# A change to a kernel

A Trainium2 kernel in Tile for eight cores. Each change is traced through the code before it is run; then its result is given, and at the end why.

## The inputs

From the reference program:

~~~python
D_MODEL = 1024
BATCH = 1
SEQ = 512
DEPTH = 1
MIX = D_MODEL // 2
GM_CHUNK = 128
GM_GROUPS = 4
GM_GW = MIX // GM_GROUPS
CONV_WIDTH = 4
LRU_BLOCKS = 8
LRU_BW = MIX // LRU_BLOCKS
LRU_C = 8.0
N_HEADS = 8
HEAD_DIM = MIX // N_HEADS
N_KV = 2
HPG = N_HEADS // N_KV
CMP_LEN = 32
CMP_STRIDE = 16
SLC_LEN = 64
SLC_TOPN = 8
WIN = 512
Q_BLOCK = 128
NSA_Q = N_HEADS * HEAD_DIM
NSA_KV = N_KV * HEAD_DIM
POOL_WINDOWS = (2, 4, 8, 16)
POOL_GROUPS = len(POOL_WINDOWS)
POOL_GW = MIX // POOL_GROUPS
N_BRANCH = 4
N_GROUPS = 4
EXPERTS_PER_GROUP = 4
N_EXPERTS = N_GROUPS * EXPERTS_PER_GROUP
EXPERT_TOPK = 2
D_EXPERT = D_MODEL // 2
EPS = 1e-6
NEG_INF = -1e30
FORCE_SCORE = 1e6
IN_SPLITS = (MIX, MIX, MIX, MIX, NSA_Q, 6 * NSA_KV, 3 * N_HEADS, MIX, N_BRANCH * D_MODEL)
N_IN = sum(IN_SPLITS)
kernel_name = 'hybrid_gated_mixers_hier_moe'
_gather_bg = jax.vmap(jax.vmap(_gather_blocks))
~~~

The reference program's inputs, by name, type and shape, before any split over the cores:

~~~text
x: bfloat16 [1, 512, 1024]
norm1_g: bfloat16 [1, 1024]
w_in: bfloat16 [1, 1024, 7960]
gm_norm_g: bfloat16 [1, 512]
gm_ws: bfloat16 [1, 4, 128, 128]
gm_b: bfloat16 [1, 4, 128]
conv_w: bfloat16 [1, 4, 512]
conv_b: bfloat16 [1, 512]
lru_wa: bfloat16 [1, 8, 64, 64]
lru_ba: bfloat16 [1, 512]
lru_wx: bfloat16 [1, 8, 64, 64]
lru_bx: bfloat16 [1, 512]
lru_lambda: bfloat16 [1, 512]
cmp_pe: bfloat16 [1, 2, 32, 64]
cmp_w1: bfloat16 [1, 2, 2, 2048, 64]
cmp_w2: bfloat16 [1, 2, 2, 64, 64]
pool_w: bfloat16 [1, 4, 128, 128]
pool_scale: bfloat16 [1, 512]
w_branch: bfloat16 [1, 4, 512, 1024]
w_out: bfloat16 [1, 1024, 1024]
norm2_g: bfloat16 [1, 1024]
router_w_group: bfloat16 [1, 1024, 4]
router_b_group: bfloat16 [1, 4]
router_w_expert: bfloat16 [1, 1024, 16]
router_b_expert: bfloat16 [1, 16]
moe_w_gate: bfloat16 [1, 16, 1024, 512]
moe_w_up: bfloat16 [1, 16, 1024, 512]
moe_w_down: bfloat16 [1, 16, 512, 1024]
final_norm_g: bfloat16 [1024]
~~~

## The kernel

This version passes the check below. Parts that the changes do not touch are left out, as marked.

~~~python
import ml_dtypes
import numpy as np
import concourse.bass as bass
from concourse import mybir
BF = mybir.dt.bfloat16
F16 = mybir.dt.float16
F32 = mybir.dt.float32
ACT = mybir.ActivationFunctionType
ALU = mybir.AluOpType
X = mybir.AxisListType.X
ALL = ("core_a", "core_b", "hbm")
QUAD = ("core_a", "core_b")
GROUPS = [list(range(8))]
EPS = 1e-6
NEG = -1e30
OFF = 1000.0
def input_shard_spec():
    return {
        "x": (None, ALL, None),
        "gm_norm_g": (None, ALL),
        "gm_ws": (None, QUAD, None, None),
        "gm_b": (None, QUAD, None),
# ... lines 23 to 35 left out
def const_tables():
    i = np.arange(128)
    eye = (i[:, None] == i[None, :]).astype(np.float32)
    diag = np.where(i[None, :] <= i[:, None], 0.0, NEG)
    t = (np.arange(4)[None, :, None] * 128 + i[:, None, None])
    n = np.arange(32)[None, None, :]
    cmask = np.where((16 * n + 31 <= t) & (n < 31), 0.0, NEG).reshape(128, 128)
    before = (i[:, None] < i[None, :]).astype(np.float32)
    upto = (i[:, None] <= i[None, :]).astype(np.float32)
    cb = np.concatenate([eye, diag, cmask, before, np.ones((128, 128)), upto], 1)
    iota = np.broadcast_to(i[None, :] - OFF, (128, 128))
    ch = np.concatenate([eye, iota], 1)
    pair = (i[:, None] % 64 == i[None, :] % 64).astype(np.float32)
    valid = (t[:, :, 0] >= 31).astype(np.float32)
    cf = np.concatenate([pair, valid], 1)
    pools = []
    for w in (2, 4, 8, 16):
        s, tt = i[:, None], i[None, :]
        inside = (s <= tt) & (s > tt - w)
        first = inside / np.minimum(tt + 1, w) - eye
        later = inside / w - eye
        corner = (s - 128 > tt - w) / w
        pools.append(np.concatenate([first, later, corner], 1))
    return (
        cb.astype(ml_dtypes.bfloat16),
        ch.astype(np.float16),
        cf.astype(np.float32),
        np.stack(pools).astype(np.float16),
    )
def kernel(tc, ins, outs):
    nc = tc.nc
    V, A, P, G, S = nc.vector, nc.scalar, nc.tensor, nc.gpsimd, nc.sync
    ins = {k: v[:] for k, v in ins.items()}
# ... lines 69 to 74 left out
    ET = mybir.EngineType
    SYNC = mybir.DependencyInfo(mybir.DependencyClass.Sync, mybir.DependencyReason.DATA)
# ... lines 77 to 79 left out
    ):
        def st(name, shape, dt, tag=None):
            return sb.tile(shape, dt, name=name, tag=tag or name)
        pending, issued = [], []
        def queue(dst, src):
            pending.append((dst, src))
        def pump(n, after=None, depth=800):
            for _ in range(min(n, len(pending))):
                dst, src = pending.pop(0)
                size = 1
                for d in dst.shape:
                    size *= d
                d = S.dma_start(out=dst, in_=src)
                if after is not None:
                    tc.add_manual_dep(d.ins, after.ins.name, SYNC, reason="pace the weight loads")
                ahead = size / 512
                for kb, prev in reversed(issued):
                    ahead += kb
                    if ahead > depth:
                        tc.add_manual_dep(d.ins, prev.ins.name, SYNC, reason="pace the weight loads")
                        break
                issued.append((size / 512, d))
        psp = tc.psum_pool(name="ps", bufs=1)
        psp_pool = psp.__enter__()
        def pt_(tag, shape, dt=F32):
            return psp_pool.tile(shape, dt, name="ps" + tag, tag=tag, bufs={"s": 4, "t": 1, "o": 1, "b": 2}[tag])
        x_sb = st("x_sb", [128, 512], BF)
        for h in range(2):
            S.dma_start(out=x_sb[64 * h : 64 * h + 64], in_=ins["x"][0, :, 512 * h : 512 * h + 512])
        pid = S.partition_id()
        cb = st("cb", [128, 768], BF)
        ch = st("ch", [128, 256], F16)
        cf = st("cf", [128, 132], F32)
        idb, dmask, cmask = cb[:, 0:128], cb[:, 128:256], cb[:, 256:384]
        before, ones, upto = cb[:, 384:512], cb[:, 512:640], cb[:, 640:768]
        idh, iota = ch[:, 0:128], ch[:, 128:256]
        pair, valid = cf[:, 0:128], cf[:, 128:132]
        idf = st("idf", [128, 128], F32)
        hc = st("hc", [128, 5], F32)
        V.memset(hc[:, 0:1], -0.5)
        V.memset(hc[:, 1:2], EPS)
        V.memset(hc[:, 2:4], 1.0)
        V.memset(hc[:, 4:5], EPS / 256)
        nhalf, epsc, epsu = hc[:, 0:1], hc[:, 1:2], hc[:, 4:5]
        A.activation(out=hc[:, 3:4], in_=hc[:, 2:3], func=ACT.Sqrt)
        A.dma_start(out=cf[:], in_=t_cf[:, :])
        def gain(name, src, eng):
            g = st(name, [128, 512], BF)
            for h in range(2):
                eng.dma_start(
                    out=g[64 * h : 64 * h + 64], in_=src[:, 512 * h : 512 * h + 512].to_broadcast([64, 512])
                )
            return g
        g1 = gain("g1", ins["norm1_g"], A)
        A.dma_start(out=ch[:], in_=t_ch[:, :])
        hi = slice(64, 128)
        rec = st("rec", [128, 515], F16)
        hid = st("hid", [128, 32], F16)
        vcD = st("vcD", [128, 4, 64], F16)
        prm = st("prm", [10, 128], BF)
        G.memset(rec[hi, 0:3], 0.0)
        G.memset(hid[:, 31:32], 0.0)
        G.memset(prm[:], 0.0)
        G.memset(vcD[:], 0.0)
        w1 = st("w1", [128, 32, 128], BF)
        V.memset(w1[0:64, :, 64:128], 0.0)
        V.memset(w1[64:128, :, 0:64], 0.0)
        win = ins["w_in"][0].rearrange("(k p) n -> p k n", p=128)
        wT = st("wT", [128, 8, 4, 2, 64], BF)
        wM = st("wM", [128, 8, 324], BF)
        wmg = st("wmg", [128, 8, 4, 128], BF)
        kvg = S.snap((pid // 4) * 64)
        c64 = S.snap(pid * 64)
        c128 = S.snap(pid * 128)
        def wload(dst, base, var, n):
            queue(dst, win[:, :, bass.ds(var + base, n)])
        wload(wT[:, :, 1, 0], 2048, c64, 64)
        wload(wT[:, :, 1, 1], 1536, c64, 64)
        wload(wT[:, :, 2, 0], 2560 + 256, kvg, 64)
        wload(wT[:, :, 2, 1], 2560 + 512, kvg, 64)
        pump(4, depth=9999)
        queue(cb[:], t_cb[:, :])
# ... lines 162 to 184 left out
        pw = st("pw", [128, 64], BF)
        queue(pw[:], ins["pool_w"][0, 0])
        gb = st("gb", [64, 128], BF)
        queue(gb[:], ins["gm_b"][0].to_broadcast([64, 128]))
        for n in (3, 1, 0, 2):
            wload(wmg[:, :, n], 3864 + 1024 * n, c128, 128)
        wb = st("wb", [128, 4, 4, 128], BF)
        for n in (3, 1, 0, 2):
            queue(wb[:, n], ins["w_branch"][0, n].rearrange("(p q) d -> p q d", q=4))
        n_mix = len(pending)
        wo = st("wo", [128, 8, 1024], BF)
        wov = ins["w_out"][0].rearrange("(k p) d -> p k d", p=128)
        for k in range(8):
            queue(wo[:, k : k + 1], wov[:, k : k + 1])
        n_out = len(pending) - n_mix
        g2 = st("g2", [128, 512], BF)
        g3 = st("g3", [128, 512], BF)
        for g, src in ((g2, ins["norm2_g"]), (g3, ins["final_norm_g"].unsqueeze(0))):
            for h in range(2):
                queue(g[64 * h : 64 * h + 64], src[:, 512 * h : 512 * h + 512].to_broadcast([64, 512]))
        wr = st("wr", [128, 8, 20], BF)
        queue(wr[:, :, 0:4], ins["router_w_group"][0].rearrange("(k p) g -> p k g", p=128))
        queue(wr[:, :, 4:20], ins["router_w_expert"][0].rearrange("(k p) g -> p k g", p=128))
        br = st("br", [64, 20], BF)
        queue(br[:, 0:4], ins["router_b_group"].to_broadcast([64, 4]))
        queue(br[:, 4:20], ins["router_b_expert"].to_broadcast([64, 16]))
        n_small = len(pending) - n_mix - n_out
        wg = st("wg", [128, 2, 8, 512], BF)
        wu = st("wu", [128, 2, 8, 512], BF)
# ... lines 214 to 216 left out
        for e in range(2):
            for w, nm in ((wg, "moe_w_gate"), (wu, "moe_w_up")):
                v = ins[nm][0, ev[e]].rearrange("o (k p) f -> p (o k) f", p=128)
                for k in range(0, 8, 2):
                    queue(w[:, e, k : k + 2], v[:, k : k + 2])
        for e in range(2):
            v = ins["moe_w_down"][0, ev[e]].rearrange("o (k p) f -> p (o k) f", p=128)
            for k in range(4):
                queue(wd[:, e, k : k + 1], v[:, k : k + 1])
        def rms(srcs, tag, tot, scale=1.0, hidden=None, up=1.0):
            sq = st("sq" + tag, [128, 512], F32, "sq")
            ss = st("ss" + tag, [128, len(srcs)], F32)
            w = 512 // len(srcs)
            for j, src in enumerate(srcs):
                A.activation(
                    out=sq[:, w * j : w * j + w], in_=src, func=ACT.Square, scale=scale, accum_out=ss[:, j : j + 1]
                )
            for j in range(len(srcs)):
                P.matmul(tot[:], pair, ss[:, j : j + 1], start=j == 0, stop=j == len(srcs) - 1)
            if hidden:
                hidden()
            rs = st("rs" + tag, [128, 2], F32)
            A.activation(out=rs[:, 0:1], in_=tot[:], func=ACT.Sqrt, scale=1.0 / 1024 / up**2, bias=epsc if up == 1.0 else epsu)
            V.reciprocal(rs[:, 1:2], rs[:, 0:1])
            return rs[:, 1:2]
        hn = st("hn", [128, 512], F16)
        rs1 = rms([x_sb[:]], "1", pt_("s", [128, 1]))
        V.scalar_tensor_tensor(hn[:], x_sb[:], rs1, g1[:], ALU.mult, ALU.mult)
        hp = pt_("s", [128, 4, 128], F16)
        for k in range(4):
            P.transpose(hp[:, k], hn[:, 128 * k : 128 * k + 128], idh)
        hT = st("hT", [128, 8, 64], F16)
        for j, nm in enumerate(("conv_b", "lru_ba", "lru_bx", "lru_lambda")):
            A.dma_start(out=prm[4 + j : 5 + j, 64:128], in_=ins[nm])
        A.dma_start(out=prm[0:4, 64:128], in_=ins["conv_w"][0])
        A.dma_start(out=prm[8:9, 0:64], in_=ins["gm_norm_g"])
        A.dma_start(out=prm[9:10, 0:64], in_=ins["pool_scale"])
        A.activation(out=hc[:, 3:4], in_=hc[:, 2:3], func=ACT.Softplus)
# ... lines 255 to 257 left out
        H = st("H", [128, 8, 8, 64], F16)
        with tc.collective(replica_groups=GROUPS, shared_outs=[H[:]], sems=2) as cc:
# ... lines 260 to 266 left out
            for j in range(2):
                cc.wait_inc(cc.sems[j], incs[j], acquire=[H[:, 4 * j : 4 * j + 4]])
        Hk = [H[:, k].rearrange("p r t -> p (r t)") for k in range(8)]
        warm = pt_("t", [128, 256])
        for k in range(14):
            P.matmul(warm[:], idh, ch[:], start=True, stop=True)
        pump(n_mix, after=ready)
        def proj(j, p=None, ks=range(8)):
            p = p or pt_("b", [128, 512])
            for k in ks:
                P.matmul(p[:], wT[:, k, j].rearrange("p a b -> p (a b)"), Hk[k], start=k == 0, stop=k == 7)
            return p
# ... lines 279 to 283 left out
        V.tensor_copy(out=qT[64:128], in_=qT[0:64])
        A.copy(out=rec[hi, 3:515], in_=pB[hi])
# ... lines 286 to 288 left out
        V.tensor_copy(out=lf[:], in_=prp[:])
        lb = st("lb", [128, 5], F32)
        V.tensor_scalar(lb[hi, 0:2], lf[hi, 5:7], 0.5, None, ALU.mult)
        A.activation(out=lb[hi, 2:3], in_=lf[hi, 7:8], func=ACT.Softplus, scale=-1.0)
# ... lines 293 to 300 left out
        A.activation(out=hc[:, 3:4], in_=hc[:, 2:3], func=ACT.Exp)
        proj(2, pC, range(4, 8))
        kT = st("kT", [128, 512], F16)
        V.tensor_copy(out=kT[:], in_=pC[:])
# ... lines 305 to 309 left out
        M = st("M", [128, 4, 324], F16)
        sS, pr, pT = {}, {}, {}
        def scores(i):
            n = 128 * (i + 1)
            sS[i] = [pt_("s", [128, 512]) for a in range(2)]
            for a in range(2):
                lo = slice(64 * a, 64 * a + 64)
                P.matmul(
                    sS[i][a][:, 0:n], qT[lo, 128 * i : n], kT[lo, 0:n], start=True, stop=False, skip_group_check=True
                )
            for a in range(2):
                P.matmul(sS[i][a][:, n - 128 : n], idb, dmask, start=False, stop=True, skip_group_check=True)
            for a in range(2):
                V.tensor_reduce(nmx[:, i, a : a + 1], sS[i][a][:, 0:n], X, ALU.max, negate=True)
        def expo(i):
            n = 128 * (i + 1)
            pr[i] = [sb.tile([128, 512], F16, name="pr%d" % a, bufs=2) for a in range(2)]
            for a in range(2):
                A.activation(
                    out=pr[i][a][:, 0:n], in_=sS[i][a][:, 0:n], func=ACT.Exp, bias=nmx[:, i, a : a + 1],
                    accum_out=rsum[:, i, 1 + a : 2 + a],
                )
        def gates(i):
            A.activation(out=gt[:, i], in_=M[:, i, 320:323], func=ACT.Tanh, scale=0.5)
        def weigh(i):
            n = 128 * (i + 1)
            V.reciprocal(coef[:, i, 1:3], rsum[:, i, 1:3])
            V.scalar_tensor_tensor(coef[:, i, 1:3], gt[:, i, 1:3], 1.0, coef[:, i, 1:3], ALU.add, ALU.mult)
            for a in range(2):
                V.tensor_scalar(pr[i][a][:, 0:n], pr[i][a][:, 0:n], coef[:, i, 1 + a : 2 + a], None, ALU.mult)
        def flip(i, eng):
            tp = pt_("t", [128, 2, 4, 128], F16)
            for a in range(2):
                for j in range(i + 1):
                    P.transpose(tp[:, a, j], pr[i][a][:, 128 * j : 128 * j + 128], idh)
            pT[i] = sb.tile([128, 2, 4, 128], F16, name="pT", bufs=2)
            (A.copy if eng is A else V.tensor_copy)(out=pT[i][:, :, 0 : i + 1], in_=tp[:, :, 0 : i + 1])
        P.matmul(yT[:], vcD[:, 0], Hk[0], start=True, stop=False, skip_group_check=True)
        def pv(i):
            for a in range(2):
                for j in range(i + 1):
                    P.matmul(
                        yT[:, 128 * i : 128 * i + 128], M[:, j, 64 * a : 64 * a + 64], pT[i][:, a, j],
                        start=False, stop=False, skip_group_check=True,
                    )
        def tokens(i, eng):
            p = pt_("b", [128, 324])
            for k in range(8):
                P.matmul(p[:, 0:323], Hk[k][:, 128 * i : 128 * i + 128], wM[:, k, 0:323], start=k == 0, stop=k == 7)
            (A.copy if eng is A else V.tensor_copy)(out=M[:, i, 0:323], in_=p[:, 0:323])
        tg = [st("tg%d" % n, [128, 512], F16) for n in range(4)]
        gate_ps = {}
        def branch_gate(n, tag="b", act=True):
            p = pt_(tag, [128, 512])
            for k in range(8):
                P.matmul(p[:], wmg[:, k, n], Hk[k], start=k == 0, stop=k == 7)
            gate_ps[n] = p
            if act:
                gate_tanh(n)
        def gate_tanh(n):
            A.activation(out=tg[n][:], in_=gate_ps[n][:], func=ACT.Tanh, scale=0.5)
        xcp = pt_("b", [128, 512])
# ... lines 372 to 374 left out
        A.activation(out=xc[hi], in_=xcp[hi], func=ACT.Identity, bias=lf[hi, 4:5])
# ... lines 376 to 381 left out
        P.matmul(rp[hi], wax[hi, 0], xc[hi], start=True, stop=True)
        P.matmul(ip[hi], wax[hi, 1], xc[hi], start=True, stop=True)
        tr, ti = st("tr", [128, 512], F32), st("ti", [128, 512], F32)
        A.activation(out=tr[hi], in_=rp[hi], func=ACT.Tanh, bias=lb[hi, 0:1], scale=0.5)
        A.activation(out=ti[hi], in_=ip[hi], func=ACT.Tanh, bias=lb[hi, 1:2], scale=0.5)
# ... lines 387 to 395 left out
        A.activation(out=la[hi], in_=tr[hi], func=ACT.Exp, bias=lb[hi, 3:4], scale=lb[hi, 3:4])
        A.activation(out=lt[hi], in_=tr[hi], func=ACT.Tanh, bias=lb[hi, 4:5], scale=lb[hi, 4:5])
        a2 = st("a2", [128, 512], F32)
# ... lines 399 to 411 left out
        pDv = pD[:].rearrange("p (n l) -> p n l", l=16)
        A.copy(out=kc[:, 0, 0:31], in_=pDv[:, 0:31])
        V.tensor_copy(out=kc[:, 1, 0:31], in_=pDv[:, 1:32])
        pv(1)
        flip(2, V)
        wsp = pt_("s", [128, 128], BF)
        P.transpose(wsp[:], ws[:], idb)
        wsT = st("wsT", [128, 128], BF)
        pep = pt_("s", [128, 32], BF)
        P.transpose(pep[:], per[:].rearrange("l c d -> l (c d)"), idb[0:32, 0:32])
        V.tensor_copy(out=kc[:, :, 31], in_=pep[:].rearrange("p (j l) -> p j l", j=2))
        V.tensor_tensor(wsT[:], wsp[:], upto, ALU.mult)
        V.tensor_copy(out=idf[:], in_=idh)
        tokens(3, V)
        pv(2)
        A.activation(out=a2[hi], in_=a2[hi], func=ACT.Sqrt)
        hq = pt_("s", [128, 512])
        for l in range(32):
            P.matmul(hq[:, 0:32], w1[:, l], kc[:, l // 16, :, l % 16], start=l == 0, stop=l == 31)
        pA = proj(0)
        hb = st("hb", [128, 1], F32)
        V.tensor_copy(out=hb[:], in_=hq[:, 31:32])
        A.activation(out=hid[:, 0:31], in_=hq[:, 0:31], func=ACT.Gelu_apprx_tanh, bias=hb[:])
# ... lines 435 to 437 left out
        A.activation(out=vg[:], in_=M[:, :, 128:192], func=ACT.Gelu_apprx_tanh)
# ... lines 439 to 450 left out
        V.tensor_copy(out=hid4[64:128], in_=hid[64:128].unsqueeze(1).to_broadcast([64, 4, 32]))
        V.tensor_copy(out=kcT[:], in_=kcp[0:64, 0:32])
# ... lines 453 to 461 left out
        with tc.collective(replica_groups=GROUPS, shared_outs=[vsa[:]], sems=1) as cc:
            inc = cc.remote_dma_broadcast_einops(vsa[:], vss[:], remote_sem=cc.sems[0], repeat="R p f -> S p R f")
            cc.wait_inc(cc.sems[0], inc, acquire=[vsa[:]])
        V.scalar_tensor_tensor(ti[hi], a2[hi], 0.5, ti[hi], ALU.mult, ALU.mult)
        pd = st("pd", [128, 512], F16)
        V.tensor_copy(out=pd[:], in_=pdp[:])
        ug = st("ug", [128, 512], F16)
        A.activation(out=ug[:], in_=pA[:], func=ACT.Gelu_apprx_tanh)
# ... lines 470 to 484 left out
        A.activation(out=cpr[:], in_=csb[:], func=ACT.Exp)
# ... lines 486 to 508 left out
        V.tensor_copy(out=cpt[:], in_=cptp[:])
# ... lines 510 to 518 left out
        def branch(n, tag, first=False, final=False):
            p = pt_(tag, [128, 512])
            for q in range(4):
                P.matmul(p[:], wb[:, n, q], Y[n][:, q], start=q == 0, stop=q == 3)
            if first:
                V.scalar_tensor_tensor(acc[:], tg[n][:], 1.0, p[:], ALU.add, ALU.mult)
            else:
                prod = sb.tile([128, 512], F32, name="prod", bufs=2)
                V.scalar_tensor_tensor(prod[:], tg[n][:], 1.0, p[:], ALU.add, ALU.mult)
                dst = mrg[:].rearrange("p s t -> p (s t)") if final else acc[:]
                last.append(V.tensor_tensor(dst, acc[:], prod[:], ALU.add))
        pump(n_out + n_small)
        pump(3)
        Y = [st("Y%d" % n, [128, 4, 512], F16) for n in range(4)]
        with tc.collective(replica_groups=GROUPS, shared_outs=[y[:] for y in Y], sems=4) as cc:
            incs = {}
            def send_y(n, src):
                incs[n] = cc.remote_dma_broadcast_einops(
                    Y[n][:], src, remote_sem=cc.sems[n], repeat="R (p q) f -> S (R p) q f", sizes=dict(q=4)
                )
# ... lines 539 to 545 left out
            V.scalar_tensor_tensor(
                mx[:], mxp[:].rearrange("p (i t) -> p i t", i=4), gmn,
                gb[:].unsqueeze(1).to_broadcast([64, 4, 128]), ALU.mult, ALU.add,
            )
            mixed = V.tensor_tensor(yab[0:64], mx[:].rearrange("p i t -> p (i t)"), ug[0:64], ALU.mult)
            send_y(0, yab[0:64])
            for n in (3, 1, 2, 0):
                cc.wait_inc(cc.sems[n], incs[n], acquire=[Y[n][:]])
        pump(5, after=mixed)
        branch(3, "b", first=True)
        branch(1, "b")
        branch_gate(0, "s")
        branch(2, "s")
        branch(0, "b", final=True)
        A.activation(out=hc[:, 3:4], in_=hc[:, 2:3], func=ACT.Sqrt)
        psp.__exit__(None, None, None)
        psp = tc.psum_pool(name="ps2", bufs=8, reuse_waits="tile")
        psp_pool = psp.__enter__()
        def ps(shape, dt=F32):
            return psp_pool.tile(shape, dt, name="psb", tag="b")
        def keep_warm(n):
            w = ps([128, 256])
            for _ in range(n):
                P.matmul(w[:], idh, ch[:], start=True, stop=True)
        MT = st("MT", [128, 8, 64], F16)
        with tc.collective(replica_groups=GROUPS, shared_outs=[MT[:]], sems=1) as cc:
            inc = cc.remote_dma_broadcast_einops(MT[:], mrg[:], remote_sem=cc.sems[0], rearrange="R p S f -> S p R f")
            cc.wait_inc(cc.sems[0], inc, acquire=[MT[:]])
        keep_warm(14)
        po = ps([128, 512])
        for h in range(2):
            r = slice(64 * h, 64 * h + 64)
            for rep in range(2):
                P.matmul(po[r], idb[r, r], x_sb[r], start=rep == 0, stop=False, skip_group_check=True)
        for k in range(8):
            for h in range(2):
                P.matmul(
                    po[64 * h : 64 * h + 64], MT[:, k], wo[:, k, 512 * h : 512 * h + 512],
                    start=False, stop=k == 7, skip_group_check=True,
                )
        pump(4, after=last[-1])
        hg = st("hg", [128, 512], F16)
        rs2 = rms([po[:]], "2", ps([128, 1]), 0.5, hidden=lambda: V.scalar_tensor_tensor(hg[:], po[:], 0.5 / 16, g2[:], ALU.mult, ALU.mult), up=16.0)
        A.activation(out=hc[:, 3:4], in_=hc[:, 2:3], func=ACT.Exp)
        tn = st("tn", [128, 512], F16)
        V.tensor_scalar(tn[:], hg[:], rs2, None, ALU.mult)
        T = st("T", [128, 4, 2, 512], F16, "wmg")
        C = st("C", [128, 4, 2], F32)
        taken = st("taken", [128, 4, 16], BF)
        with tc.collective(replica_groups=GROUPS, shared_outs=[T[:], C[:], taken[:]], sems=3) as cc:
            inc = 0
            for h in range(2):
                inc += cc.remote_dma_broadcast_einops(
                    T[:, :, h], tn[64 * h : 64 * h + 64], remote_sem=cc.sems[0],
                    repeat="R (p q) f -> S (R p) q f", sizes=dict(q=4),
                )
            ttp = ps([128, 4, 128], F16)
            for k in range(4):
                P.transpose(ttp[:, k], hg[:, 128 * k : 128 * k + 128], idh)
            tt = st("tt", [128, 4, 2, 64], F16)
            V.tensor_copy(out=tt[:].rearrange("p k h t -> p (k h t)"), in_=ttp[:].rearrange("p k t -> p (k t)"))
# ... lines 607 to 628 left out
            V.tensor_scalar(r1[:, 5:6], r1[:, 4:5], 1.0, r1[:, 2:3], ALU.add, ALU.mult)
            V.tensor_scalar(cm2[:], em[:], top[:, 1:2], r1[:, 4:5], ALU.is_equal, ALU.mult)
            V.reciprocal(r1[:, 6:7], r1[:, 5:6])
            V.tensor_tensor(cmb[:], cmb[:], cm2[:], ALU.add)
            gone = V.tensor_scalar(cmb[:], cmb[:], r1[:, 6:7], None, ALU.mult)
            inc2 = cc.remote_dma_broadcast_einops(
                C[:], cmb[:], remote_sem=cc.sems[1], rearrange="R (p q) (S e) -> S (R p) q e", sizes=dict(q=4, e=2)
            )
            picks = st("picks", [64, 16], BF)
            V.tensor_scalar(picks[:], cmb[:], 0.0, None, ALU.is_gt)
            inc3 = cc.remote_dma_broadcast_einops(
                taken[:], picks[:], remote_sem=cc.sems[2], repeat="R (p q) e -> S (R p) q e", sizes=dict(q=4)
            )
            cc.wait_inc(cc.sems[0], inc, acquire=[T[:]])
            cc.wait_inc(cc.sems[1], inc2, acquire=[C[:]])
            cc.wait_inc(cc.sems[2], inc3, acquire=[taken[:]])
        h2 = st("h2", [128, 512], F32, "a2")
        V.tensor_scalar(h2[:], po[:], 0.5, None, ALU.mult)
        pump(99, after=gone)
        keep_warm(18)
        msk = st("msk", [128, 4, 2], BF)
        V.tensor_scalar(msk[:], C[:], 0.0, None, ALU.is_gt)
        cw16 = st("cw16", [128, 4, 2], F16)
        pos = ps([128, 4, 2])
        P.matmul(
            pos[:].rearrange("p q e -> p (q e)"), before, msk[:].rearrange("p q e -> p (q e)"),
            start=True, stop=False, skip_group_check=True,
        )
        for j in range(3):
            P.matmul(
                pos[:, j + 1 : 4], ones, msk[:, j : j + 1].to_broadcast([128, 3 - j, 2]),
                start=False, stop=j == 2, skip_group_check=True,
            )
        pm = st("pm", [128, 4, 2], F16)
        V.scalar_tensor_tensor(pm[:], msk[:], -OFF, pos[:], ALU.mult, ALU.add)
        sel = st("sel", [128, 4, 2, 128], F16, "la")
        V.tensor_tensor(
            sel[:].rearrange("p q e s -> p (q e) s"), iota.unsqueeze(1).to_broadcast([128, 8, 128]),
            pm[:].rearrange("p q e -> p (q e)").unsqueeze(2).to_broadcast([128, 8, 128]), ALU.is_equal,
        )
        V.tensor_copy(out=cw16[:], in_=C[:])
        XT = st("XT", [128, 8, 2, 128], F16, "Y0")
        for k2 in range(4):
            p = ps([128, 2, 256])
            for kk in range(2):
                k = 2 * k2 + kk
                for q in range(4):
                    P.matmul(
                        p[:, kk], T[:, q, k // 4, 128 * (k % 4) : 128 * (k % 4) + 128],
                        sel[:, q].rearrange("p e s -> p (e s)"), start=q == 0, stop=q == 3,
                    )
            (V.tensor_copy if k2 % 2 else A.copy)(
                out=XT[:, 2 * k2 : 2 * k2 + 2].rearrange("p k e s -> p k (e s)"), in_=p[:]
            )
        selT = st("selT", [128, 2, 4, 128], F16, "tr")
        wsl = st("wsl", [128, 2], F32)
        wsp2 = ps([128, 2])
        for e in range(2):
            p = ps([128, 4, 128], F16)
# ... lines 688 to 695 left out
        cnt = st("cnt", [1, 1], mybir.dt.int32)
# ... lines 697 to 699 left out
        for e in range(2):
            pg, pu = ps([128, 4, 128]), ps([128, 4, 128])
            for f in range(4):
                for k in range(8):
                    P.matmul(pg[:, f], wg[:, e, k, 128 * f : 128 * f + 128], XT[:, k, e], start=k == 0, stop=k == 7)
            for f in range(4):
                for k in range(8):
                    P.matmul(pu[:, f], wu[:, e, k, 128 * f : 128 * f + 128], XT[:, k, e], start=k == 0, stop=k == 7)
            sg = sb.tile([128, 4, 128], F32, name="sg", bufs=2)
            A.activation(out=sg[:], in_=pg[:], func=ACT.Tanh, scale=0.5)
            V.scalar_tensor_tensor(sg[:], sg[:], 1.0, pg[:], ALU.add, ALU.mult)
            V.tensor_tensor(hd[:, e], sg[:], pu[:], ALU.mult)
        for e in range(2):
            for h in range(2):
                p = ps([128, 512])
                for f in range(4):
                    P.matmul(p[:], hd[:, e, f], wd[:, e, f, 512 * h : 512 * h + 512], start=f == 0, stop=f == 3)
                if h:
                    V.tensor_scalar(o[:, e, h], p[:], wsl[:, e : e + 1], None, ALU.mult)
                else:
                    A.mul(o[:, e, h], p[:], wsl[:, e : e + 1])
        O = st("O", [128, 2, 8, 256], BF, "H")
        op = [st("op%d" % c, [128, 2, 4, 256], BF, "Y%d" % (2 + c)) for c in range(2)]
        def overflow():
            full = ps([128, 4, 16])
            P.matmul(
                full[:].rearrange("p q e -> p (q e)"), before, taken[:].rearrange("p q e -> p (q e)"),
                start=True, stop=False, skip_group_check=True,
            )
            for j in range(3):
                P.matmul(
                    full[:, j + 1 : 4], ones, taken[:, j : j + 1].to_broadcast([128, 3 - j, 16]),
                    start=False, stop=j == 2, skip_group_check=True,
                )
            late = st("late", [128, 4, 16], BF)
            V.tensor_scalar(late[:], full[:], 128.0, None, ALU.is_ge)
            S.dma_start(out=lated[:, :].rearrange("(p q) e -> p q e", q=4), in_=late[:])
            mine = st("mine", [64, 16], BF)
            S.dma_start(out=mine[:], in_=lated[bass.ds(S.snap(pid * 64), 64), :])
            V.scalar_tensor_tensor(cmb[:], cmb[:], 0.5, mine[:], ALU.mult, ALU.mult)
            tnp = ps([128, 4, 128], F16)
            for k in range(4):
                P.transpose(tnp[:, k], tn[:, 128 * k : 128 * k + 128], idh)
            V.tensor_copy(out=tt[:].rearrange("p k h t -> p k (h t)"), in_=tnp[:])
            with tc.For_i(0, 16, 1) as e:
                for w, nm in ((wg, "moe_w_gate"), (wu, "moe_w_up"), (wd, "moe_w_down")):
                    S.dma_start(out=w[:, 0], in_=ins[nm][0, bass.ds(e, 1)].rearrange("o (k p) f -> p (o k) f", p=128))
                pg, pu = ps([64, 512]), ps([64, 512])
                for p, w in ((pg, wg), (pu, wu)):
                    for k in range(8):
                        P.matmul(p[:], tt[:, k % 4, k // 4], w[:, 0, k], start=k == 0, stop=k == 7)
                sg = st("sgo", [64, 512], F32, "sq")
                A.activation(out=sg[:], in_=pg[:], func=ACT.Tanh, scale=0.5)
                V.scalar_tensor_tensor(sg[:], sg[:], 1.0, pg[:], ALU.add, ALU.mult)
                V.tensor_tensor(sg[:], sg[:], pu[:], ALU.mult)
                ho = st("ho", [64, 512], BF, "tg0")
                V.tensor_scalar(ho[:], sg[:], cmb[:, 0:1], None, ALU.mult)
                V.tensor_copy(out=cm2[:, 0:15], in_=cmb[:, 1:16])
                V.tensor_copy(out=cmb[:, 0:15], in_=cm2[:, 0:15])
                hop = ps([128, 4, 64], BF)
                for f in range(4):
                    P.transpose(hop[:, f], ho[:, 128 * f : 128 * f + 128], idb[0:64, 0:64])
                hoT = st("hoT", [128, 4, 64], BF, "tg1")
                V.tensor_copy(out=hoT[:], in_=hop[:])
                p = ps([128, 512])
                for h in range(2):
                    for f in range(4):
                        P.matmul(
                            p[64 * h : 64 * h + 64], hoT[:, f], wd[:, 0, f, 512 * h : 512 * h + 512],
                            start=f == 0, stop=f == 3, skip_group_check=True,
                        )
                V.tensor_tensor(h2[:], h2[:], p[:], ALU.add)
        lated = nc.dram_tensor("lated", [512, 16], BF)
        with tc.collective(replica_groups=GROUPS, shared_outs=[O[:]], sems=2) as cc:
            incs = []
            for c in range(2):
                for q in range(4):
                    p = ps([128, 2, 256])
                    for h in range(2):
                        for e in range(2):
                            P.matmul(
                                p[:, h], selT[:, e, q], o[:, e, h, 256 * c : 256 * c + 256], start=e == 0, stop=e == 1
                            )
                    (V.tensor_copy if q % 2 else A.copy)(out=op[c][:, :, q], in_=p[:])
                incs.append(
                    sum(
                        cc.remote_dma_broadcast_einops(
                            O[64 * h : 64 * h + 64, c], op[c][:, h], remote_sem=cc.sems[c],
                            rearrange="R (S p) q f -> S (p q) R f",
                        )
                        for h in range(2)
                    )
                )
            most = nc.values_load(cnt[0:1, 0:1], min_val=0, max_val=512)
            with tc.If(most > 128):
                overflow()
            A.activation(out=hc[:, 3:4], in_=hc[:, 2:3], func=ACT.Sqrt)
            sums = []
            for c in range(2):
                p = ps([128, 256])
                P.matmul(p[:], idf, h2[:, 256 * c : 256 * c + 256], start=True, stop=False, skip_group_check=True)
                sums.append(p)
            fg = st("fg", [128, 2, 256], BF)
            def gained(c):
                V.tensor_tensor(fg[:, c], sums[c][:], g3[:, 256 * c : 256 * c + 256], ALU.mult)
            for c in range(2):
                cc.wait_inc(cc.sems[c], incs[c], acquire=[O[:, c]])
                for r in range(8):
                    P.matmul(sums[c][:], idb, O[:, c, r], start=False, stop=r == 7, skip_group_check=True)
                if c == 0:
                    gained(0)
        rs3 = rms([p[:] for p in sums], "3", ps([128, 1]), hidden=lambda: gained(1))
        F = st("F", [128, 2, 4, 2, 256], BF, "wT")
        rsq = st("rsq", [128, 4, 1], F32)
        with tc.collective(replica_groups=GROUPS, shared_outs=[F[:], rsq[:]], sems=3) as cc:
            incs = [
                sum(
                    cc.remote_dma_broadcast_einops(
                        F[:, c, :, h], fg[64 * h : 64 * h + 64, c], remote_sem=cc.sems[c],
                        repeat="R (p q) f -> S (R p) q f", sizes=dict(q=4),
                    )
                    for h in range(2)
                )
                for c in range(2)
            ]
            inc = cc.remote_dma_broadcast_einops(
                rsq[:], rs3[0:64], remote_sem=cc.sems[2], repeat="R (p q) f -> S (R p) q f", sizes=dict(q=4)
            )
            for c in range(2):
                cc.wait_inc(cc.sems[c], incs[c], acquire=[F[:, c]])
            cc.wait_inc(cc.sems[2], inc, acquire=[rsq[:]])
        ov = out[0].rearrange("(p q) (h c d) -> p q h c d", q=4, h=2, c=2)
        for c in range(2):
            for q in range(4):
                if q == 3 and c:
                    A.mul(F[:, c, q], F[:, c, q], rsq[:, q])
                else:
                    V.tensor_scalar(F[:, c, q], F[:, c, q], rsq[:, q], None, ALU.mult)
            for h in range(2):
                S.dma_start(out=ov[:, :, h, c], in_=F[:, c, :, h])
        psp.__exit__(None, None, None)
~~~

## The check

Each version is built for the chip and then run in the instruction-level simulator with its race detector on. The run must end, and the outputs must be finite and agree with the reference within bounds. A version can fail by a data race, a semaphore race, a deadlock, NaN or inf, wrong values, a read of memory that it has not written, or a refusal by the build. The simulator fills memory that was never written with NaN and refuses most reads of bytes that still belong to an earlier tile. Tile gives a tile its slot at its first write; tiles of one tag take their slots in the order in which the code first writes them, while other ready work may be reordered; a deadlock over slots is found when the kernel is built.

## Change 1, to the kernel above

~~~diff
--- before.py
+++ after.py
@@ -47,7 +47,8 @@
     ch = np.concatenate([eye, iota], 1)
     pair = (i[:, None] % 64 == i[None, :] % 64).astype(np.float32)
     valid = (t[:, :, 0] >= 31).astype(np.float32)
-    cf = np.concatenate([pair, valid], 1)
+    quad = (i[:, None] // 4 == i[None, :] // 4).astype(np.float32)
+    cf = np.concatenate([pair, valid, quad], 1)
     pools = []
     for w in (2, 4, 8, 16):
         s, tt = i[:, None], i[None, :]
@@ -109,12 +110,12 @@
         pid = S.partition_id()
         cb = st("cb", [128, 768], BF)
         ch = st("ch", [128, 256], F16)
-        cf = st("cf", [128, 132], F32)
+        cf = st("cf", [128, 260], F32)
         idb, dmask, cmask = cb[:, 0:128], cb[:, 128:256], cb[:, 256:384]
         before, ones, upto = cb[:, 384:512], cb[:, 512:640], cb[:, 640:768]
         idh, iota = ch[:, 0:128], ch[:, 128:256]
-        pair, valid = cf[:, 0:128], cf[:, 128:132]
-        idf = st("idf", [128, 128], F32)
+        pair, valid, quad = cf[:, 0:128], cf[:, 128:132], cf[:, 132:260]
+        perm = st("perm", [128, 2, 2, 128], F32)
         hc = st("hc", [128, 5], F32)
         V.memset(hc[:, 0:1], -0.5)
         V.memset(hc[:, 1:2], EPS)
@@ -141,6 +142,7 @@
         G.memset(hid[:, 31:32], 0.0)
         G.memset(prm[:], 0.0)
         G.memset(vcD[:], 0.0)
+        G.memset(perm[:], 0.0)
         w1 = st("w1", [128, 32, 128], BF)
         V.memset(w1[0:64, :, 64:128], 0.0)
         V.memset(w1[64:128, :, 0:64], 0.0)
@@ -198,10 +200,13 @@
             queue(wo[:, k : k + 1], wov[:, k : k + 1])
         n_out = len(pending) - n_mix
         g2 = st("g2", [128, 512], BF)
-        g3 = st("g3", [128, 512], BF)
-        for g, src in ((g2, ins["norm2_g"]), (g3, ins["final_norm_g"].unsqueeze(0))):
-            for h in range(2):
-                queue(g[64 * h : 64 * h + 64], src[:, 512 * h : 512 * h + 512].to_broadcast([64, 512]))
+        g3 = st("g3", [128, 256], BF)
+        for h in range(2):
+            queue(g2[64 * h : 64 * h + 64], ins["norm2_g"][:, 512 * h : 512 * h + 512].to_broadcast([64, 512]))
+        queue(
+            g3[:].rearrange("(m c) f -> m c f", c=4),
+            ins["final_norm_g"].rearrange("(o c f) -> o c f", o=1, c=4).to_broadcast([32, 4, 256]),
+        )
         wr = st("wr", [128, 8, 20], BF)
         queue(wr[:, :, 0:4], ins["router_w_group"][0].rearrange("(k p) g -> p k g", p=128))
         queue(wr[:, :, 4:20], ins["router_w_expert"][0].rearrange("(k p) g -> p k g", p=128))
@@ -223,16 +228,16 @@
             v = ins["moe_w_down"][0, ev[e]].rearrange("o (k p) f -> p (o k) f", p=128)
             for k in range(4):
                 queue(wd[:, e, k : k + 1], v[:, k : k + 1])
-        def rms(srcs, tag, tot, scale=1.0, hidden=None, up=1.0):
+        def rms(srcs, tag, tot, scale=1.0, hidden=None, up=1.0, pairs=pair):
             sq = st("sq" + tag, [128, 512], F32, "sq")
             ss = st("ss" + tag, [128, len(srcs)], F32)
-            w = 512 // len(srcs)
+            w = srcs[0].shape[1]
             for j, src in enumerate(srcs):
                 A.activation(
                     out=sq[:, w * j : w * j + w], in_=src, func=ACT.Square, scale=scale, accum_out=ss[:, j : j + 1]
                 )
             for j in range(len(srcs)):
-                P.matmul(tot[:], pair, ss[:, j : j + 1], start=j == 0, stop=j == len(srcs) - 1)
+                P.matmul(tot[:], pairs, ss[:, j : j + 1], start=j == 0, stop=j == len(srcs) - 1)
             if hidden:
                 hidden()
             rs = st("rs" + tag, [128, 2], F32)
@@ -421,7 +426,12 @@
         P.transpose(pep[:], per[:].rearrange("l c d -> l (c d)"), idb[0:32, 0:32])
         V.tensor_copy(out=kc[:, :, 31], in_=pep[:].rearrange("p (j l) -> p j l", j=2))
         V.tensor_tensor(wsT[:], wsp[:], upto, ALU.mult)
-        V.tensor_copy(out=idf[:], in_=idh)
+        for x in range(2):
+            for c in range(2):
+                V.tensor_copy(
+                    out=perm[:, x, c].rearrange("k (p q h c) -> k h p q c", q=2, h=2, c=2)[:, :, :, :, c],
+                    in_=idh.rearrange("k (h p x q) -> k h p x q", h=2, x=2, q=2)[:, :, :, x],
+                )
         tokens(3, V)
         pv(2)
         A.activation(out=a2[hi], in_=a2[hi], func=ACT.Sqrt)
@@ -559,10 +569,10 @@
         branch(0, "b", final=True)
         A.activation(out=hc[:, 3:4], in_=hc[:, 2:3], func=ACT.Sqrt)
         psp.__exit__(None, None, None)
-        psp = tc.psum_pool(name="ps2", bufs=8, reuse_waits="tile")
+        psp = tc.psum_pool(name="ps2", bufs=1, reuse_waits="tile")
         psp_pool = psp.__enter__()
-        def ps(shape, dt=F32):
-            return psp_pool.tile(shape, dt, name="psb", tag="b")
+        def ps(shape, dt=F32, tag="b"):
+            return psp_pool.tile(shape, dt, name="ps" + tag, tag=tag, bufs={"b": 6, "m": 2}[tag])
         def keep_warm(n):
             w = ps([128, 256])
             for _ in range(n):
@@ -587,6 +597,8 @@
         hg = st("hg", [128, 512], F16)
         rs2 = rms([po[:]], "2", ps([128, 1]), 0.5, hidden=lambda: V.scalar_tensor_tensor(hg[:], po[:], 0.5 / 16, g2[:], ALU.mult, ALU.mult), up=16.0)
         A.activation(out=hc[:, 3:4], in_=hc[:, 2:3], func=ACT.Exp)
+        h2 = st("h2", [128, 512], F32, "a2")
+        A.mul(h2[:], po[:], 0.5)
         tn = st("tn", [128, 512], F16)
         V.tensor_scalar(tn[:], hg[:], rs2, None, ALU.mult)
         T = st("T", [128, 4, 2, 512], F16, "wmg")
@@ -642,10 +654,17 @@
             cc.wait_inc(cc.sems[0], inc, acquire=[T[:]])
             cc.wait_inc(cc.sems[1], inc2, acquire=[C[:]])
             cc.wait_inc(cc.sems[2], inc3, acquire=[taken[:]])
-        h2 = st("h2", [128, 512], F32, "a2")
-        V.tensor_scalar(h2[:], po[:], 0.5, None, ALU.mult)
         pump(99, after=gone)
-        keep_warm(18)
+        sums = [ps([128, 256], tag="m") for x in range(2)]
+        def to_quarters(src, start):
+            for x in range(2):
+                for c in range(2):
+                    P.matmul(
+                        sums[x][:], perm[:, x, c], src[:, 256 * c : 256 * c + 256],
+                        start=start and c == 0, stop=False, skip_group_check=True,
+                    )
+        to_quarters(h2, True)
+        keep_warm(4)
         msk = st("msk", [128, 4, 2], BF)
         V.tensor_scalar(msk[:], C[:], 0.0, None, ALU.is_gt)
         cw16 = st("cw16", [128, 4, 2], F16)
@@ -662,13 +681,23 @@
         pm = st("pm", [128, 4, 2], F16)
         V.scalar_tensor_tensor(pm[:], msk[:], -OFF, pos[:], ALU.mult, ALU.add)
         sel = st("sel", [128, 4, 2, 128], F16, "la")
-        V.tensor_tensor(
-            sel[:].rearrange("p q e s -> p (q e) s"), iota.unsqueeze(1).to_broadcast([128, 8, 128]),
-            pm[:].rearrange("p q e -> p (q e)").unsqueeze(2).to_broadcast([128, 8, 128]), ALU.is_equal,
-        )
+        for q in range(4):
+            V.tensor_tensor(
+                sel[:, q], iota.unsqueeze(1).to_broadcast([128, 2, 128]),
+                pm[:, q].unsqueeze(2).to_broadcast([128, 2, 128]), ALU.is_equal,
+            )
         V.tensor_copy(out=cw16[:], in_=C[:])
         XT = st("XT", [128, 8, 2, 128], F16, "Y0")
-        for k2 in range(4):
+        first = [ps([128, 256]) for k in range(4)]
+        for q in range(4):
+            for k in range(4):
+                P.matmul(
+                    first[k][:], T[:, q, 0, 128 * k : 128 * k + 128], sel[:, q].rearrange("p e s -> p (e s)"),
+                    start=q == 0, stop=q == 3,
+                )
+        for k in range(4):
+            (V.tensor_copy if k % 2 else A.copy)(out=XT[:, k].rearrange("p e s -> p (e s)"), in_=first[k][:])
+        for k2 in range(2, 4):
             p = ps([128, 2, 256])
             for kk in range(2):
                 k = 2 * k2 + kk
@@ -709,17 +738,15 @@
             A.activation(out=sg[:], in_=pg[:], func=ACT.Tanh, scale=0.5)
             V.scalar_tensor_tensor(sg[:], sg[:], 1.0, pg[:], ALU.add, ALU.mult)
             V.tensor_tensor(hd[:, e], sg[:], pu[:], ALU.mult)
-        for e in range(2):
-            for h in range(2):
+        for h in range(2):
+            for e in range(2):
                 p = ps([128, 512])
                 for f in range(4):
                     P.matmul(p[:], hd[:, e, f], wd[:, e, f, 512 * h : 512 * h + 512], start=f == 0, stop=f == 3)
-                if h:
+                if e:
                     V.tensor_scalar(o[:, e, h], p[:], wsl[:, e : e + 1], None, ALU.mult)
                 else:
                     A.mul(o[:, e, h], p[:], wsl[:, e : e + 1])
-        O = st("O", [128, 2, 8, 256], BF, "H")
-        op = [st("op%d" % c, [128, 2, 4, 256], BF, "Y%d" % (2 + c)) for c in range(2)]
         def overflow():
             full = ps([128, 4, 16])
             P.matmul(
@@ -741,6 +768,8 @@
             for k in range(4):
                 P.transpose(tnp[:, k], tn[:, 128 * k : 128 * k + 128], idh)
             V.tensor_copy(out=tt[:].rearrange("p k h t -> p k (h t)"), in_=tnp[:])
+            ex = st("ex", [128, 512], F32, "tg2")
+            V.memset(ex[:], 0.0)
             with tc.For_i(0, 16, 1) as e:
                 for w, nm in ((wg, "moe_w_gate"), (wu, "moe_w_up"), (wd, "moe_w_down")):
                     S.dma_start(out=w[:, 0], in_=ins[nm][0, bass.ds(e, 1)].rearrange("o (k p) f -> p (o k) f", p=128))
@@ -768,73 +797,54 @@
                             p[64 * h : 64 * h + 64], hoT[:, f], wd[:, 0, f, 512 * h : 512 * h + 512],
                             start=f == 0, stop=f == 3, skip_group_check=True,
                         )
-                V.tensor_tensor(h2[:], h2[:], p[:], ALU.add)
+                V.tensor_tensor(ex[:], ex[:], p[:], ALU.add)
+            to_quarters(ex, False)
         lated = nc.dram_tensor("lated", [512, 16], BF)
-        with tc.collective(replica_groups=GROUPS, shared_outs=[O[:]], sems=2) as cc:
-            incs = []
-            for c in range(2):
-                for q in range(4):
-                    p = ps([128, 2, 256])
-                    for h in range(2):
+        most = nc.values_load(cnt[0:1, 0:1], min_val=0, max_val=512)
+        O = st("O", [128, 2, 8, 256], BF, "H")
+        op = [st("op%d" % x, [128, 2, 4, 256], BF, "Y%d" % (2 + x)) for x in range(2)]
+        fg = st("fg", [128, 2, 256], BF)
+        F = st("F", [128, 2, 2, 4, 256], BF, "wT")
+        with tc.collective(replica_groups=GROUPS, shared_outs=[O[:], F[:]], sems=4) as cc:
+            inco, incf = [], []
+            for x in range(2):
+                for h in range(2):
+                    for q in range(2):
+                        p = ps([128, 2, 256])
                         for e in range(2):
                             P.matmul(
-                                p[:, h], selT[:, e, q], o[:, e, h, 256 * c : 256 * c + 256], start=e == 0, stop=e == 1
+                                p[:].rearrange("p c f -> p (c f)"), selT[:, e, 2 * x + q], o[:, e, h],
+                                start=e == 0, stop=e == 1,
                             )
-                    (V.tensor_copy if q % 2 else A.copy)(out=op[c][:, :, q], in_=p[:])
-                incs.append(
-                    sum(
-                        cc.remote_dma_broadcast_einops(
-                            O[64 * h : 64 * h + 64, c], op[c][:, h], remote_sem=cc.sems[c],
-                            rearrange="R (S p) q f -> S (p q) R f",
-                        )
-                        for h in range(2)
+                        if x and h and q:
+                            A.copy(out=op[x][:, q, 2], in_=p[:, 0])
+                            V.tensor_copy(out=op[x][:, q, 3], in_=p[:, 1])
+                        else:
+                            (V.tensor_copy if q else A.copy)(out=op[x][:, q, 2 * h : 2 * h + 2], in_=p[:])
+                inco.append(
+                    cc.remote_dma_broadcast_einops(
+                        O[:, x], op[x][:].rearrange("p q c f -> p (q c) f"), remote_sem=cc.sems[x],
+                        rearrange="R (S p) m f -> S (p m) R f",
                     )
                 )
-            most = nc.values_load(cnt[0:1, 0:1], min_val=0, max_val=512)
             with tc.If(most > 128):
                 overflow()
             A.activation(out=hc[:, 3:4], in_=hc[:, 2:3], func=ACT.Sqrt)
-            sums = []
-            for c in range(2):
-                p = ps([128, 256])
-                P.matmul(p[:], idf, h2[:, 256 * c : 256 * c + 256], start=True, stop=False, skip_group_check=True)
-                sums.append(p)
-            fg = st("fg", [128, 2, 256], BF)
-            def gained(c):
-                V.tensor_tensor(fg[:, c], sums[c][:], g3[:, 256 * c : 256 * c + 256], ALU.mult)
-            for c in range(2):
-                cc.wait_inc(cc.sems[c], incs[c], acquire=[O[:, c]])
+            for x in range(2):
+                cc.wait_inc(cc.sems[x], inco[x], acquire=[O[:, x]])
                 for r in range(8):
-                    P.matmul(sums[c][:], idb, O[:, c, r], start=False, stop=r == 7, skip_group_check=True)
-                if c == 0:
-                    gained(0)
-        rs3 = rms([p[:] for p in sums], "3", ps([128, 1]), hidden=lambda: gained(1))
-        F = st("F", [128, 2, 4, 2, 256], BF, "wT")
-        rsq = st("rsq", [128, 4, 1], F32)
-        with tc.collective(replica_groups=GROUPS, shared_outs=[F[:], rsq[:]], sems=3) as cc:
-            incs = [
-                sum(
+                    P.matmul(sums[x][:], idb, O[:, x, r], start=False, stop=r == 7, skip_group_check=True)
+                rs3 = rms([sums[x][:]], "3%d" % x, ps([128, 1]), pairs=quad)
+                V.scalar_tensor_tensor(fg[:, x], sums[x][:], rs3, g3[:], ALU.mult, ALU.mult)
+                incf.append(
                     cc.remote_dma_broadcast_einops(
-                        F[:, c, :, h], fg[64 * h : 64 * h + 64, c], remote_sem=cc.sems[c],
-                        repeat="R (p q) f -> S (R p) q f", sizes=dict(q=4),
+                        F[:, x].rearrange("p q c f -> p (q c) f"), fg[:, x], remote_sem=cc.sems[2 + x],
+                        repeat="R (p m) f -> S (R p) m f", sizes=dict(m=8),
                     )
-                    for h in range(2)
-                )
-                for c in range(2)
-            ]
-            inc = cc.remote_dma_broadcast_einops(
-                rsq[:], rs3[0:64], remote_sem=cc.sems[2], repeat="R (p q) f -> S (R p) q f", sizes=dict(q=4)
-            )
-            for c in range(2):
-                cc.wait_inc(cc.sems[c], incs[c], acquire=[F[:, c]])
-            cc.wait_inc(cc.sems[2], inc, acquire=[rsq[:]])
-        ov = out[0].rearrange("(p q) (h c d) -> p q h c d", q=4, h=2, c=2)
-        for c in range(2):
-            for q in range(4):
-                if q == 3 and c:
-                    A.mul(F[:, c, q], F[:, c, q], rsq[:, q])
-                else:
-                    V.tensor_scalar(F[:, c, q], F[:, c, q], rsq[:, q], None, ALU.mult)
-            for h in range(2):
-                S.dma_start(out=ov[:, :, h, c], in_=F[:, c, :, h])
+                )
+            for x in range(2):
+                cc.wait_inc(cc.sems[2 + x], incf[x], acquire=[F[:, x]])
+        ov = out[0].rearrange("(p x q) d -> p x q d", x=2, q=2)
+        for x in range(2):
+            S.dma_start(out=ov[:, x], in_=F[:, x].rearrange("p q c f -> p q (c f)"))
         psp.__exit__(None, None, None)
~~~

### Trace

1. Hunks, in order.
 - `const_tables`: `quad` is added, so the `cf` table goes from 132 to 260 columns.
 - Tiles: `cf` becomes [128,260]. `idf` is replaced by `perm` [128,2,2,128] F32.
 - `G.memset(perm[:], 0.0)` is added.
 - `g3` becomes [128,256], filled by one DMA with a split partition dimension.
 - `rms`: `w` now comes from the source shape, and a `pairs` operand is added.
 - `perm` is filled by four strided VectorE copies.
 - Pool `ps2`: tags "b" (6) and "m" (2).
 - `h2` is written earlier, by ScalarE.
 - `sums` and `to_quarters` are added, and `keep_warm` goes from 18 to 4.
 - `sel` is built per q. `first` takes four banks and fills XT for k=0..3.
 - The down-projection loops are swapped.
 - Overflow accumulates into `ex` (tag "tg2"), then calls `to_quarters(ex, False)`.
 - The last two collectives become one: O and F shared, four semaphores. `rsq` is gone and the stores are reshaped.

2. Does every column of `perm` and `cf` have a writer? The `cf` DMA copies the whole table. The lines declaring `t_cf` are left out. `perm` is zeroed on GpSimd, then VectorE writes through (p q h c) with p=16 and c fixed. The output strides are h 2, p 8, q 4; the input (h p x q) has h 64, p 4, q 1 and offset 2x. Both shapes are [128,2,16,2]: a partition dimension and three free ones. Tile orders the memset before the copies, so no column is left as NaN.

3. What does `to_quarters` compute? `perm[k,x,c,m]` is 1 for m=8p+4q+2h+c and k=64h+4p+2x+q. Thus `sums[x][m]` takes h2 row (h, token 4p+2x+q), columns 256c to 256c+255. First trip: x=0,c=0,m=0 reads row 0, columns 0..255. Last: x=1,c=1,m=127 has p=15,q=1,h=1, so it reads row 127, columns 256..511. Each output row gets one nonzero contribution.

4. Do the start flags keep the other half? For each x, c=0 has start=True and c=1 has False. Each `sums[x]` is padded to its own bank. The PSUM page of the Trainium skill says a start clears bits across that bank and later writes accumulate where bits are set. The c=0 matmul writes all 128 rows and 256 columns, so c=1 adds zeros or values. The overflow call passes False and also adds. Banks differ between x=0 and x=1, so neither start disturbs the other.

5. Could six "b" slots deadlock? Two "m" tiles stay live to the end. `po` is now last read by `A.mul(h2[:], po[:], 0.5)`, before routing. At dispatch, `pos` ends with `pm`, and four `first` tiles coexist. They are first written in k order and emptied before the k2=2 tile must reuse a slot. An expert holds pg and pu; the next pair makes four. Overflow's loop holds pg, pu, hop and p. Lines 688 to 695 and the routing lines are partly left out; printed demand stays within six, and 6+2 fills eight banks.

6. Dispatch: `first[k]` uses `T[:, q, 0, 128k:128k+128]` for k=0..3; the remaining loop covers k=4..7, where k//4=1. XT is fully written. `sel[:, q]`, iota and `pm[:, q]` all broadcast to [128,2,128]. Every XT column has a writer before the gate matmuls.

7. Does the combine land in the quarter layout? For x=0,h=0,q=0 the output is `selT[:,e,0]` times `o[:,e,0]`, 512 fp32 values, exactly one bank. It goes into op[0][:,0,0:2]. For x=1,h=1,q=1 the index is selT 3, and p[:,0] goes to quarter 2 and p[:,1] to quarter 3. The send has m=4q+2h+c and destination partition 8p+m, the row of step 3, with 16*8=128 rows.

8. That last trip has ScalarE and VectorE reading one bank. The PSUM page makes simultaneous reads a collision. Tile serializes two engines on one bank of one tensor, and both reads are of the same `p`, so they do not overlap.

9. Semaphores: sems 0 and 1 each receive one O send, sems 2 and 3 one F send. Waits use inco[x] and incf[x] separately. Can an early peer overwrite live bytes in F? F is listed in `shared_outs`, and the old tile wT was last used by the projections; it is a different buffer and semaphore from O. Neither increment can meet the other's wait. The removed `rsq` wait guarded only rsq, which has no reader left.

10. Normalization: `w` is 512 for the first two calls and 256 for the last two. `quad` groups four partitions, one token's four quarters, so tot covers 1024 values and scale 1/1024 fits. `fg` reads one PSUM tensor, a [128,1] scalar and SBUF g3. F[:,x] gets partition 16R+p, m=4q+quarter; stores address row 4(16R+p)+2x+q, all 512 rows once.

11. Overflow: `ex` is zeroed, accumulated 16 times, then permuted once before the If closes. The O matmuls follow. h2 is not counted twice, since only ex enters the second call. The tg2 slot grows by 1 KiB; its reader `branch(2)` is long past. Net SBUF growth is about 2.5 KiB; the total cannot be formed.

12. Is `g3[:].rearrange("(m c) f -> m c f", c=4)` a legal DMA destination? Its dimensions are four rows × 32, one row × 4, and 256 elements. The DMA page warns that a non-leading SBUF dimension stepping whole partitions builds and runs but mis-addresses on trn2, the DGE taking the partition from dimension 0 only. Under that rule, rows not divisible by four stay unwritten and neighbouring bytes are overwritten. The SBUF page says flat indexing instead reads such a step as another partition; then row 4m+c gets quarter c, covering all 128 rows as step 10 needs. Which reading the simulator takes is not settled by printed lines. This place remains open.

13. Weighing: layout, banks, semaphores and shapes close. The riskiest access is the g3 load; the line making its intended values right is `.to_broadcast([32, 4, 256])` against four-row groups, provided the pattern is read flat. If the chip's rule is enforced, unwritten g3 rows would be met first. Since the page says such a pattern builds and runs, and all else agrees, a pass is forecast with modest confidence.

Verdict before the run: it passes the check (chance of passing: 57 in 100).

### Result

The version read memory that it had not written, or went out of bounds.

~~~text
concourse.bass_interp.WorkerFailure: Worker process crashed during simulation: 1 (exit code 1), 2 (exit code 1), 3 (exit code 1), 4 (exit code 1), 5 (exit code 1), 6 (exit code 1), 7 (exit code 1), 8 (exit code 1)
Worker 1 raised ValueError: g3_152: access pattern [[1024, 32], [1, 1024]] at element offset 0, with 2-byte elements, spans bytes [0, 2048) of each partition, counted from the tensor's first byte there, but the tensor's bytes there are [0, 512). On trn2 a run past the end does not wrap into the next partition: it lands on whatever is allocated after the tensor in the same one. Keep the access inside the tensor, or allocate one tensor that covers the whole range
(The other workers' errors are in this exception's `raised`, and on stderr.)
~~~

## Trying a fix

Step 12 left this open. The flat destination of `g3` merges to [[1024, 32], [1, 1024]]: 1024 two-byte elements are 2048 bytes, while 256 columns hold 512. The repair must keep each group's four rows in dimension 0.

~~~diff
--- before.py
+++ after.py
@@ -204,8 +204,6 @@
         for h in range(2):
             queue(g2[64 * h : 64 * h + 64], ins["norm2_g"][:, 512 * h : 512 * h + 512].to_broadcast([64, 512]))
-        queue(
-            g3[:].rearrange("(m c) f -> m c f", c=4),
-            ins["final_norm_g"].rearrange("(o c f) -> o c f", o=1, c=4).to_broadcast([32, 4, 256]),
-        )
+        for m in range(32):
+            queue(g3[4 * m : 4 * m + 4], ins["final_norm_g"].rearrange("(c f) -> c f", c=4))
         wr = st("wr", [128, 8, 20], BF)
         queue(wr[:, :, 0:4], ins["router_w_group"][0].rearrange("(k p) g -> p k g", p=128))
~~~

Each of 32 loads writes four adjacent partitions, 512 bytes in each, and row 4m+c receives quarter c, so all 128 rows are covered. `n_small` is taken from the length of `pending` and follows the larger count. No space is added. More loads meet the reader of `g3`, which Tile must wait for. The main risk is a fault that the stopped simulation had not reached, such as a race in the merged collective; a pass is likely. Chance of passing: 83 in 100.

The patched version passed the check.

The run confirms that the 32 separate loads of `g3` cure the fault, and it showed no second fault; the patched version was not run on a chip. One load becomes 32, each on only four partitions, and the change is otherwise kept. The cause's "must keep each group's four rows in dimension 0" is too strong: by the rule, separate loads may also take one quarter each, with dimension 0 stepping four rows.

## Why change 1 failed

The deciding rule is in the message and in the Trainium skill's DMA page: an SBUF operand of a DMA takes its partition from dim 0 alone, and later steps run along that partition's row. Before the change, each load of `g3` covered 64 adjacent partitions through dim 0 and stayed inside a 512-column row.

A chip would be harmed too: by that page, such a pattern builds and runs. Here 1536 bytes past each addressed row would be overwritten, and rows not divisible by four would miss their gain.

The trace in hindsight. Step 12 found the place and the rule, then went wrong: "The SBUF page says flat indexing instead reads such a step as another partition". That holds only for the pattern's arithmetic, and the step dropped what the page says next, that the chip does not read it so. No two rules conflicted: "This place remains open" could hold for what the simulator does, but not for the chip. Comparing the span of the dims after dim 0 with one row would have shown the fault.

Step 13 then took "builds and runs" as a reason for a pass, although the same warning goes on to mis-addressing. Even without the bounds check, a run by the chip's rule would have left gains unwritten, hence NaN in this simulator. Its "unwritten g3 rows would be met first" is false too: the run was refused at the DMA's own access past the tile, before any row of `g3` was read.

Step 9 is also loose. `F` takes the tag of `wT`, and saying that `wT` was last used by the projections on this core does not show that peers' sends are held until then; `F[:]` in `shared_outs` is the printed declaration. The patched version keeps those lines and passes, so no fault is shown there.

To carry over. When a change rearranges an SBUF tile so that its partition dimension is split in an operand of a DMA or a compute instruction, write the pattern as [step, count] pairs and check that the dims after dim 0, counted from the operand's start in the row, stay within the bytes of one row.
